# A change to a kernel

A Trainium2 kernel in Tile. Each change is traced through the code before it is run; then its result is given, and at the end why.

## The inputs

From the reference program:

~~~python
D_MODEL = 1024
BATCH = 1
SEQ = 1024
DEPTH = 1
DEC_BATCH = 8
DEC_SEQ = 1
PAST_LEN = 1024
PAGE_SIZE = 128
HEAD_DIM = 64
NSA_HEADS = 8
NSA_KV_HEADS = 2
NSA_REP = NSA_HEADS // NSA_KV_HEADS
CMP_LEN = 32
CMP_STRIDE = 16
SEL_LEN = 64
SEL_TOPK = 16
WINDOW = 512
Q_BLOCK = 128
ROPE_THETA = 10000.0
GDN_HEADS = 4
GDN_DK = 128
GDN_DV = 128
CONV_W = 4
GDN_CHUNK = 64
NSA_Q_W = NSA_HEADS * HEAD_DIM
NSA_KV_W = NSA_KV_HEADS * HEAD_DIM
GDN_QK_W = GDN_HEADS * GDN_DK
GDN_V_W = GDN_HEADS * GDN_DV
GDN_CONV_CH = 2 * GDN_QK_W + GDN_V_W
MIX_W = NSA_Q_W + GDN_V_W
IN_W = NSA_Q_W + 6 * NSA_KV_W + 3 * NSA_HEADS + GDN_CONV_CH + GDN_V_W + 2 * GDN_HEADS
_FF_RAW = -(-8 * D_MODEL // 3)
D_FF = -(-_FF_RAW // 256) * 256
NEG = -1e30
SEL_BONUS = 1e4
EPS = 1e-6
kernel_name = 'hybrid_nsa_gdn_decode_step'
F32 = jnp.float32
_drawn_inputs = setup_inputs
def setup_inputs(seed: int = 0) -> dict:
    key = jax.random.key(seed)
    ks = jax.random.split(key, 20)
    n_pages = PAST_LEN // PAGE_SIZE
    n_pool = DEC_BATCH * n_pages * 5 // 4
    w_buf = min(WINDOW, PAST_LEN)
    G, dh = NSA_KV_HEADS, HEAD_DIM
    nrm = jax.random.normal
    page_table = jax.random.permutation(ks[0], n_pool)[:DEC_BATCH * n_pages].reshape(DEC_BATCH, n_pages).astype(jnp.int32)
    return {
        'x_prompt': nrm(ks[1], (BATCH, SEQ, D_MODEL), F32),
        'x_sample': nrm(ks[2], (DEC_BATCH, DEC_SEQ, D_MODEL), F32),
        'cache_nsa_kv': nrm(ks[3], (DEPTH, n_pool, PAGE_SIZE, 4, G, dh), F32),
        'cache_nsa_win': nrm(ks[4], (DEPTH, DEC_BATCH, w_buf, 2, G, dh), F32),
        'state_gdn_S': 0.1 * nrm(ks[5], (DEPTH, DEC_BATCH, GDN_HEADS, GDN_DK, GDN_DV), F32),
        'state_gdn_conv': nrm(ks[6], (DEPTH, DEC_BATCH, CONV_W - 1, GDN_CONV_CH), F32),
        'page_table': page_table,
        'norm_mix': 1.0 + 0.02 * nrm(ks[7], (DEPTH, D_MODEL), F32),
        'w_in': nrm(ks[8], (DEPTH, D_MODEL, IN_W), F32) * D_MODEL ** -0.5,
        'nsa_cmp_pe': 0.1 * nrm(ks[9], (DEPTH, 2, CMP_LEN, dh), F32),
        'nsa_cmp_w': nrm(ks[10], (DEPTH, 2, CMP_LEN, dh, dh), F32) * (CMP_LEN * dh) ** -0.5,
        'gdn_conv_w': 0.5 * nrm(ks[11], (DEPTH, CONV_W, GDN_CONV_CH), F32),
        'gdn_a_log': jnp.log(jax.random.uniform(ks[12], (DEPTH, GDN_HEADS), F32, 1.0, 16.0)),
        'gdn_dt_bias': jnp.log(jnp.expm1(jax.random.uniform(ks[13], (DEPTH, GDN_HEADS), F32, 0.001, 0.1))),
        'gdn_norm': 1.0 + 0.02 * nrm(ks[14], (DEPTH, GDN_DV), F32),
        'w_out': nrm(ks[15], (DEPTH, MIX_W, D_MODEL), F32) * MIX_W ** -0.5,
        'norm_ffn': 1.0 + 0.02 * nrm(ks[16], (DEPTH, D_MODEL), F32),
        'w_gate_up': nrm(ks[17], (DEPTH, D_MODEL, 2 * D_FF), F32) * D_MODEL ** -0.5,
        'w_down': nrm(ks[18], (DEPTH, D_FF, D_MODEL), F32) * D_FF ** -0.5,
        'norm_final': 1.0 + 0.02 * nrm(ks[19], (D_MODEL,), F32),
    }
def setup_inputs(seed=0):
    import zlib
    import numpy as np
    out = dict(_drawn_inputs(seed))
    spreads = {}
    factors = {'gdn_norm': 6.652, 'norm_ffn': 4.133, 'norm_final': 2.824}
    for name, (base, spread) in spreads.items():
        noise = np.random.default_rng([zlib.crc32(name.encode()), seed]).standard_normal(out[name].shape)
        drawn = base * np.exp(spread * noise) if base else spread * noise
        out[name] = __import__('jax').numpy.asarray(drawn.astype(out[name].dtype))
    for name, factor in factors.items():
        out[name] = (out[name] * factor).astype(out[name].dtype)
    return out
~~~

## The kernel

This version passes the check below. Parts that the changes do not touch are left out, as marked.

~~~python
from contextlib import ExitStack
from itertools import chain
import numpy as np
import concourse.bass as bass
import concourse.tile as tile
from concourse import mybir
from concourse._compat import with_exitstack
F32 = mybir.dt.float32
F32R = mybir.dt.float32r
BF = mybir.dt.bfloat16
I32 = mybir.dt.int32
AF = mybir.ActivationFunctionType
OP = mybir.AluOpType
AX = mybir.AxisListType
D = 1024
T = 1024
# ... lines 17 to 69 left out
def hybrid_step(ctx, tc, A, O):
    nc = tc.nc
    mm, tr = nc.tensor.matmul, nc.tensor.transpose
    V, S, G = nc.vector, nc.scalar, nc.gpsimd
# ... lines 74 to 83 left out
    def pool(name, bufs=1, side="left", space=None):
# ... lines 85 to 98 left out
    m_scr = dram.tile([D, NT], F32, name="m_scr")
# ... lines 100 to 114 left out
        live = [[0.0, None, g] for g in streams]
# ... lines 116 to 130 left out
        V.tensor_tensor(l, src, h.bitcast(F32), op=OP.subtract)
# ... lines 132 to 155 left out
    be = mp.tile([128, 9, 4], F32, name="be")
# ... lines 157 to 174 left out
    def softplus(pool, x, shape):
        e = pool.tile(shape, F32, name="spe")
        V.scalar_tensor_tensor(e, x, -1.0, x, op0=OP.mult, op1=OP.max)
        S.activation(e, e, AF.Exp, scale=-1.0)
        s1, z2, r1 = (pool.tile(shape, F32, name=n) for n in ("sp1", "sp2", "spr"))
        V.tensor_scalar(s1, e, 2.0, None, op0=OP.add)
        V.reciprocal(s1, s1)
        V.tensor_tensor(s1, s1, e, op=OP.mult)
        V.tensor_tensor(z2, s1, s1, op=OP.mult)
# ... lines 184 to 186 left out
        V.scalar_tensor_tensor(r1, r1, 1.0, s1, op0=OP.add, op1=OP.mult)
        V.tensor_scalar(e, x, 0.0, None, op0=OP.max)
        V.scalar_tensor_tensor(r1, r1, 2.0, e, op0=OP.mult, op1=OP.add)
# ... lines 190 to 193 left out
    def conv_channels(start, pc, xh, xl):
# ... lines 195 to 206 left out
        for m in (4, 5, 6, 7, 8, 9, 10, 11, 0, 1, 2, 3):
# ... lines 208 to 217 left out
            S.activation(acc, raw[:, 0:T], AF.Copy, scale=tap[:, 0:1])
# ... lines 219 to 257 left out
    def in_proj(left):
# ... lines 259 to 267 left out
        def load(px, ts):
            out = []
            for t in ts:
                src, n, c0 = tokens(t)
                x = px.tile([128, D], F32, name="x", bufs=9)
# ... lines 273 to 275 left out
        def normalise(px, xt):
            v = px.tile([128, 3], F32, name="v")
            V.memset(v, 1.0)
            for i, (n, c0, x) in enumerate(xt):
                sq = px.tile([128, D], F32, name="xsq", bufs=1)
                S.activation(sq[:n], x[:n], AF.Square, accum_out=v[:n, i:i + 1])
            m = len(xt)
            V.tensor_scalar(v[:, :m], v[:, :m], 1.0 / D, EPS, op0=OP.mult, op1=OP.add)
# ... lines 284 to 308 left out
        def weights(pw, cols, ncol, loaded=None, raw8=None):
            wh, wl = [], []
            for k in range(8):
# ... lines 312 to 316 left out
                S.activation(h[:, :ncol], raw[:, :ncol], AF.Copy, scale=gain[:, k:k + 1])
# ... lines 318 to 482 left out
    def gating(gp):
# ... lines 484 to 489 left out
        S.activation(be, gab[:, :, 28:32], AF.Exp, scale=-1.0)
        V.tensor_scalar(be, be, 1.0, None, op0=OP.add)
        V.reciprocal(be, be)
        V.tensor_scalar(nbe, be[:, :8], -1.0, None, op0=OP.mult)
        gf = ga[:, :8].rearrange("p c h -> p (c h)")
        p = bank("gd")
        mm(p[:, 0:32], lhsT=uinc, rhs=gf, start=True, stop=True)
        mm(p[:, 32:64], lhsT=ones, rhs=gf, start=True, stop=True)
# ... lines 498 to 502 left out
        V.tensor_tensor(kgs, pt, gc, op=OP.subtract)
# ... lines 504 to 506 left out
    HB = [128, 4, 128]
    def sumsq(gw, pv, tag):
        sq = gw.tile(HB, F32, name="sq", bufs=1)
        S.activation(sq, pv, AF.Square)
        ss = gw.tile([128, 4], F32, name=tag + "ss")
        V.tensor_reduce(out=ss, in_=sq, op=OP.add, axis=AX.X)
        V.tensor_scalar(ss, ss, EPS, None, op0=OP.add)
        return rsqrt(gw, ss, [128, 4], tag)
# ... lines 515 to 594 left out
            Y, XTn, Xn, Z = tiles("Y"), tiles("XTn"), tiles("Xn"), tiles("Z")
# ... lines 596 to 699 left out
        V.tensor_tensor(aq, p, aq, op=OP.mult)
# ... lines 701 to 703 left out
    def scan_output(gw, out, c, qg, aq, vn, S0, zt):
# ... lines 705 to 710 left out
        sq = gw.tile(HB, F32, name="sq", bufs=1)
        S.activation(sq, p, AF.Square)
        os_ = gw.tile([128, 4], F32, name="oss")
        V.tensor_reduce(out=os_, in_=sq, op=OP.add, axis=AX.X)
# ... lines 715 to 825 left out
    def small_streams(cw, cst, start, done, tail):
# ... lines 827 to 840 left out
        with pool("rs", 1, "right") as op:
# ... lines 842 to 942 left out
    def score_maxima(aw, st, q, g, i):
# ... lines 944 to 949 left out
        for br, nm, n, k0 in ((0, "c", 64, 0), (1, "s", nk, 0), (2, "w", nw_, w0)):
            full = n - n % 512
            pieces = [(a, 512) for a in range(0, full, 512)] + ([(full, n - full)] if n > full else [])
            for y, (a, w) in enumerate(pieces):
                per = min(4, 512 // w)
                for h0 in range(0, 4, per):
# ... lines 956 to 978 left out
                    for h in range(per):
                        S.activation(pv[:, h], pv[:, h], AF.Exp, bias=nb[:, y, br, h0 + h:h0 + h + 1],
                                     accum_out=sm[:, y, br, h0 + h:h0 + h + 1])
# ... lines 982 to 1009 left out
        V.tensor_tensor(sm, sm, pw.bitcast(F32), op=OP.mult)
        s1, t1, z2, r1 = (aw.tile(sh, F32, name=n) for n in ("s1", "t1", "z2", "r1"))
        V.tensor_scalar(s1, sm, 1.0, None, op0=OP.add)
# ... lines 1013 to 1015 left out
        V.tensor_tensor(z2, t1, t1, op=OP.mult)
# ... lines 1017 to 1023 left out
        V.scalar_tensor_tensor(r1, r1, 1.0, t1, op0=OP.add, op1=OP.mult)
# ... lines 1025 to 1084 left out
    def sample_gdn_body(gw):
# ... lines 1086 to 1095 left out
        sq = gw.tile([128, 64], F32, name="sg_sq", bufs=1)
        csf = cs[:, 0:8].rearrange("p m b -> p (m b)")
        V.tensor_tensor(sq, csf, csf, op=OP.mult)
        p = bank("g")
        mm(p[:, 0:64], lhsT=ones, rhs=sq, start=True, stop=True)
        ss = gw.tile([128, 64], F32, name="sg_ss", bufs=1)
        V.tensor_scalar(ss, p[:, 0:64], EPS, None, op0=OP.add)
        yield 0.6, 3.0
        rs = rsqrt(gw, ss, [128, 64], "sg")
        V.tensor_scalar(rs[:, 0:32], rs[:, 0:32], 128 ** -0.5, None, op0=OP.mult)
        kq = gw.tile([128, 2, 4, 8], F32, name="sg_kq", bufs=1)
        V.tensor_tensor(kq.rearrange("p a h b -> p (a h b)"), csf, rs, op=OP.mult)
        q_, k_ = kq[:, 0], kq[:, 1]
        qk = gw.tile([128, 4, 8], F32, name="sg_qk", bufs=1)
        V.tensor_tensor(qk, q_, k_, op=OP.mult)
# ... lines 1111 to 1137 left out
        V.tensor_tensor(vn, vn, bt, op=OP.mult)
        V.tensor_tensor(o, pv[:, :, 0], eg, op=OP.mult)
        V.tensor_tensor(qk, qk, vn, op=OP.mult)
        V.tensor_tensor(o, o, qk, op=OP.add)
# ... lines 1142 to 1156 left out
        sq = gw.tile([128, 32], F32, name="sg_sq2", bufs=1)
        of = o.rearrange("p h b -> p (h b)")
        V.tensor_tensor(sq, of, of, op=OP.mult)
        p = bank("g")
        mm(p[:, 0:32], lhsT=ones, rhs=sq, start=True, stop=True)
        ss = gw.tile([128, 32], F32, name="sg_ss2", bufs=1)
        V.tensor_scalar(ss, p[:, 0:32], 1.0 / 128, EPS, op0=OP.mult, op1=OP.add)
        ro = rsqrt(gw, ss, [128, 32], "so")
        V.tensor_tensor(of, of, ro, op=OP.mult)
        S.activation(zs, zs, AF.Silu)
        V.scalar_tensor_tensor(o, o, nw, zs, op0=OP.mult, op1=OP.mult)
# ... lines 1168 to 1171 left out
    def sample_attention_body(cw, cst, sa, sw):
# ... lines 1173 to 1199 left out
        S.activation(gt, gab[:8, 8, :24], AF.Exp, scale=-1.0)
        V.tensor_scalar(gt, gt, 1.0, None, op0=OP.add)
# ... lines 1202 to 1210 left out
        for grp in range(2):
# ... lines 1212 to 1279 left out
            def soft(k, a, b):
                V.tensor_reduce(out=nb[:, k:k + 1], in_=Sc[:, a:b], op=OP.max, axis=AX.X, negate=True)
                S.activation(Sc[:, a:b], Sc[:, a:b], AF.Exp, bias=nb[:, k:k + 1], accum_out=sm[:, k:k + 1])
# ... lines 1283 to 1374 left out
        at.tiles, at.pool = H, hp
        return at
    def residual(op, hT):
        for t in range(9):
            n, c0 = (128, 128 * t) if t < 8 else (NB, T)
            raw = op.tile([128, D], F32, name="xraw", bufs=1)
            ld(raw[:n], xp[c0:c0 + n] if t < 8 else xs)
            x = op.tile([128, D], F32R, name="xr", bufs=1)
# ... lines 1383 to 1450 left out
    def norm_stats(op, hT, r, c):
# ... lines 1452 to 1454 left out
        S.activation(acc[:, :n0], hT(0, t0), AF.Square)
        yield
        sq = []
        for m in range(1, 9):
            if m < 8:
                sq.append(op.tile([128, 384], F32, name="mraw", bufs=2))
                S.activation(sq[-1][:, :n0], hT(m, t0), AF.Square)
            if m > 1:
                (V if m % 2 == 0 or c == 2 else G).tensor_tensor(acc[:, :n0], acc[:, :n0], sq[m - 2][:, :n0], op=OP.add)
# ... lines 1464 to 1470 left out
        for x, a, n in pieces(c):
            V.tensor_scalar(v[:n, x:x + 1], p[:n, x:x + 1], 1.0 / D, EPS, op0=OP.mult, op1=OP.add)
# ... lines 1473 to 1496 left out
    def token_sums(hT, B, hp, tw):
# ... lines 1498 to 1507 left out
        for n in ("T3", "T2", "T1"):
# ... lines 1509 to 1518 left out
        yield from parts("T1", ha[:, :, n1])
# ... lines 1520 to 1529 left out
    def gu_raw(gw, k2, cols, slot=None):
# ... lines 1531 to 1538 left out
        (eng or V).tensor_tensor(l, src, h.bitcast(F32), op=OP.subtract)
    def pair_tiles(gw, ht, u, slots=range(7)):
# ... lines 1541 to 1545 left out
    def plain_weights(gw, j, dst, slots, eng=None):
# ... lines 1547 to 1619 left out
    ORDER = ("X", (0, 0)), ("V", "T3"), ("X", "T2"), ("Y", (1, 0)), ("X", "T1"), ("V", "T4"), ("X", (1, 1))
# ... lines 1621 to 1687 left out
    def combo(pools, b, x, shape, dtype=F32R):
        name = SLOT[b]
        return pools[name[0] == "T"].tile(shape, dtype, name=name + "hl"[x])
# ... lines 1691 to 1697 left out
    def group_build(pools, r, g, C, spare=None):
# ... lines 1699 to 1703 left out
        def part(step, b, src):
            def hi():
                c = combo(pools, b, g % 2, [128, 2, 2, HN])
# ... lines 1707 to 1719 left out
        if spare is not None:
# ... lines 1721 to 1729 left out
            part(11, "T1", t1)
# ... lines 1731 to 1744 left out
        part(14, "T1", b11)
        part(18, "T3", b12)
        part(22, "T2", b22)
        part(28, "T4", b21)
        return run(plan, 36)
    def down_raw(gw, v):
        raw = gw.tile([128, 4, 256], F32, name=f"q{9 - v % 2}")
        g, m = v // 4, v % 4
        ld(raw, A['w_down'][0, 128 + 512 * g:640 + 512 * g, 256 * m:256 * m + 256].rearrange("(k p) c -> p k c", p=128))
        return [raw[:, 2 * k:2 * k + 2, 128 * x:128 * x + 128] for x in range(2) for k in range(2)]
    def down_tiles(gw, tw, v):
        t = [(tw if x == 13 else gw).tile([128, 2, 2, 256], F32R, name=f"q{x}")
             for x in ((13, 11, 12, 10) if v % 2 else (4, 5, 6, 7))[:2 if straight(v // 4) else 4]]
        return [t[n // 2][:, n % 2] for n in range(4 if straight(v // 4) else 7)]
    def straight_pair(C, w, acc, m, prep):
        for x in range(2):
            for h in range(2):
                p = ps_now[0].tile([128, 2, 512], F32, name="Z", bufs=4)[:, :, :258]
                for q in range(2):
                    for k2 in range(2):
                        bh, bl = C[k2, h]
                        for k in range(2):
                            c = slice(128 * k, 128 * k + 128)
                            for j, (y, b) in enumerate(((0, bh), (0, bl), (1, bh))):
                                mm(p[:, q], lhsT=w[2 * x + k2][:, y, c], rhs=b[:, k, 258 * q:258 * q + 258],
                                   start=k2 == 0 and k == 0 and j == 0, stop=k2 == 1 and k == 1 and j == 2)
                        next(prep, None)
                a = acc(m + x, slice(HN * h, HN * h + HN)).rearrange("p (q n) -> p q n", q=2)
                V.tensor_tensor(a, a, p, op=OP.add)
    def down_pair(C, w, acc, m, prep, first):
        banks = {}
        for n, (tag, b) in enumerate(ORDER):
            new = tag not in banks
            if new:
                banks[tag] = ps_now[0].tile([128, 2, 512], F32, name="Z", bufs=4)
            p = banks[tag][:, :, :258]
            bh, bl = C[b]
            for q in range(2):
                for k in range(2):
                    c = slice(128 * k, 128 * k + 128)
                    for j, (x, y) in enumerate(((0, bh), (0, bl), (1, bh))):
                        mm(p[:, q], lhsT=w[n][:, x, c], rhs=y[:, k, 258 * q:258 * q + 258],
                           start=new and k == 0 and j == 0, stop=k == 1 and j == 2, skip_group_check=True)
                if not q:
                    next(prep, None)
            m1, h = ((0, 0), (1, 1), (1, 0), (0, 0), (1, 1), (1, 0), (0, 1))[n]
            a = acc(m + m1, slice(HN * h, HN * h + HN)).rearrange("p (q n) -> p q n", q=2)
            if first and n in (0, 1, 2, 6):
                S.copy(a, p)
            else:
                V.tensor_tensor(a, a, p, op=OP.add)
            next(prep, None)
    def last_weights(gw, pools):
        gs, wd = [], []
        gf = combo(pools, "T1", 1, [128, D], F32)
        ld(gf, _ap(A['norm_final'], 0, [[0, 128], [1, D]]))
        for x, j in enumerate((0, 21)):
            for dst, b, src in ((gs, ((0, 0), "T3")[x], g_scr[j]),
                                (wd, ("T2", (1, 0))[x], A['w_down'][0, 128 * j:128 * j + 128])):
                n = src.shape[-1]
                raw = gw.tile([128, n], F32, name=f"q{2 * x + (dst is wd)}")
                ld(raw, src)
                t = combo(pools, b, 1, [128, 2, n])
                S.copy(t[:, 0], raw)
                V.tensor_tensor(t[:, 1], raw, t[:, 0].bitcast(F32), op=OP.subtract)
                dst.append((t[:, 0], t[:, 1]))
                yield
        yield gs, wd, gf
    def last_down(fw, pools, acc, gs, wd, gf):
        for t in range(9):
            c0 = 128 * t if t < 8 else NT - 128
            y = combo(pools, ("T4", (1, 1))[t % 2], 1, [128, D], F32)
            p = ps_now[0].tile([128, 1024], F32, name="Y", bufs=3)
            for hf in range(2):
                cc = slice(512 * hf, 512 * hf + 512)
                for m in range(4 * hf, 4 * hf + 4):
                    mm(p[:, 128 * m:128 * m + 128], lhsT=acc(m, slice(c0, c0 + 128)), rhs=ident, is_transpose=True,
                       start=m == 4 * hf, stop=False)
                for n, (gh, gl_) in enumerate(gs):
                    h, l = wd[n]
# ... lines 1825 to 1831 stand in the diff
            V.tensor_scalar(u, ss, -0.5, None, op0=OP.mult)
# ... lines 1833 to 1842 stand in the diff
    mix_stack.close()
    with tail, pool("hn") as hp, pool("gw") as gw:
        gff = gw.tile([128, 8], F32, name="gff")
        ld(gff, _ap(A['norm_ffn'], 0, [[1, 128], [128, 8]]))
        B = {(k, n): [hp.tile([128, 4, HN], F32R, name=f"b{k}{n}{x}") for x in "hl"] for k in range(2) for n in range(2)}
        with pool("psc", space=PSUM) as ps:
            psum_phase(ps, mm=4, Y=2)
            S, V, G = InOrder(tc, S), InOrder(tc, V), InOrder(tc, G)
            op = oq
            wo, mix, wraw = last_out
            wraw.append(out_raw(op, 4, gw, 12))
            w0 = [gw.tile([128, 2, 512], F32R, name=f"q{x}") for x in range(4)]
            p0 = plain_weights(gw, 0, w0, (8, 7))
            next(p0)
            n2 = CUTS[2][1]
            cut = slice(CUTS[2][0], NT)
            norm = [norm_ffn(op, hT, rn, B, gff, c) for c in range(3)]
            raws = [mix_raw(op, 2, k, ("mraw", "sqo")[k // 2]) for k in range(4)]
            next(norm[0])
            banks = []
            NE = 5
            for m in range(NE):
                if m > 1:
                    wo.append(out_weights(op, m, wraw[m - 2], gw, ((4, 5), (6, 9), (10, 11))[m - 2], (V, G)[m % 2]))
                banks.append(bank("g" if m % 3 == 2 else "mm")[:, :n2])
                out_part(banks[m], wo[m], mix, range(4), n2)
            def mixes(ks):
                for k in ks:
                    h = op.tile([128, 384], F32R, name="mh", bufs=8)
                    l = op.tile([128, 384], F32R, name="ml", bufs=8)
                    split(h[:, :n2], l[:, :n2], raws[k][:, :n2])
                    mix.append((k, h, l))
            for x in range(3):
                next(norm[0])
            mixes((0, 1))
            next(norm[0])
            mixes((2, 3))
            for _ in norm[0]:
                pass
            next(norm[1])
            stats = norm_stats(op, hT, rn, 2)
            keep = Stores()
            for m in range(8):
                if m >= NE:
                    banks.append(bank("g" if m % 3 == 2 else "mm")[:, :n2])
                out_part(banks[m], wo[m], mix, range(4, 8) if m < NE else range(8), n2)
                V.tensor_tensor(hT(m, cut), hT(m, cut), banks[m], op=OP.add)
                keep.flush()
                keep.put(h_scr[m][:, cut], hT(m, cut))
                next(stats)
                if m < 2:
                    wo.append(out_weights(op, m + 5, eng=(V, G)[m]))
                elif m == 2:
                    wo.append(out_weights(op, 7, None, gw, (4, 5), G))
                next(norm[1], None)
                if m > 2:
                    next(p0, None)
            keep.flush()
            for x in norm[0], norm[1], p0:
                for _ in x:
                    pass
            s0, s1 = (ring(gw, "si", 10, [128, NT]) for _ in range(2))
            w1 = [gw.tile([128, 2, 512], F32R, name=f"q{x}") for x in (4, 5, 6, 9)]
            p1 = plain_weights(gw, 21, w1, (7, 8))
            todo, pools = [], [hp]
            def last_norm():
                next(stats)
                yield
                yield from p1
                next(norm[2])
                yield
                yield from norm[2]
                op_stack.close()
                pools.append(tail.enter_context(pool("tw", 1, "right")))
                todo.append(token_sums(hT, B, hp, pools[1]))
            early = last_norm()
            def before():
                for _ in range(3):
                    next(early, None)
            def after():
# ... lines 1923 to 1930 left out
            sums, tw = todo[0], pools[1]
# ... lines 1932 to 1945 left out
        with pool("psd", space=PSUM) as ps:
# ... lines 1947 to 1957 left out
            for u in range(20):
# ... lines 1959 to 1963 left out
                else:
# ... lines 1965 to 1968 left out
                    prep = both(pair_weights(w_next, *a[0]), group_build(pools, gr, 0, C[0], spare))
# ... lines 1970 to 1977 left out
        with pool("psf", space=PSUM) as ps:
# ... lines 1979 to 1982 left out
            for v in range(20):
# ... lines 1984 to 1990 left out
                if i == 0:
                    if g in (0, 2):
                        res = [combo(pools, b, 1, [128, 2, NT], F32) for b in ("T4", "T1")]
# ... lines 1994 to 1996 left out
                    if g < 4:
                        build = group_build(pools, group_raw(gw, g + 1), g + 1, C[g + 1])
                    else:
                        build = last_weights(gw, pools)
# ... lines 2001 to 2018 left out
        with pool("pse", space=PSUM) as ps:
            psum_phase(ps)
            last_down(gw, pools, acc, *[x for x in last if x][0])
# ... lines 2022 to 2042 left out
~~~

## The check

Each version is built for the chip and then run in the instruction-level simulator with its race detector on. The run must end, and the outputs must be finite and agree with the reference within bounds. A version can fail by a data race, a semaphore race, a deadlock, NaN or inf, wrong values, a read of memory that it has not written, or a refusal by the build. The simulator fills memory that was never written with NaN and refuses most reads of bytes that still belong to an earlier tile. Tile gives a tile its slot at its first write; tiles of one tag take their slots in the order in which the code first writes them, while other ready work may be reordered; a deadlock over slots is found when the kernel is built.

## Change 1, to the kernel above

~~~diff
--- before.py
+++ after.py
@@ -1825,7 +1825,9 @@
                     for k, (a, b) in enumerate(((gh, h), (gh, l), (gl_, h))):
                         mm(p[:, cc], lhsT=a[:, c0:c0 + 128], rhs=b[:, cc], start=False, stop=n == 1 and k == 2)
             ss = fw.tile([128, 1], F32, name="yss", bufs=2)
-            S.activation(y, p, AF.Square, accum_out=ss)
+            sq = combo(pools, "T1", 1, [128, D], F32)
+            S.activation(sq, p, AF.Square, accum_out=ss)
+            V.tensor_tensor(y, p, gf, op=OP.mult)
             V.tensor_scalar(ss, ss, 1.0 / D, EPS, op0=OP.mult, op1=OP.add)
             rs, v, u = (fw.tile([128, 1], F32, name="rs_" + x + "y") for x in "ytu")
             V.tensor_scalar(rs.bitcast(I32), ss.bitcast(I32), -0.5, 1597463007.0, op0=OP.mult, op1=OP.add)
@@ -1833,10 +1835,12 @@
             for _ in range(3):
                 V.scalar_tensor_tensor(v, rs, u, rs, op0=OP.mult, op1=OP.mult)
                 V.scalar_tensor_tensor(rs, v, 1.5, rs, op0=OP.add, op1=OP.mult)
-            V.scalar_tensor_tensor(y, p, rs, gf, op0=OP.mult, op1=OP.mult)
             if t < 8:
+                S.activation(y, y, AF.Copy, scale=rs)
                 ld(y_p[0, c0:c0 + 128], y)
             else:
+                S.activation(y[:, :512], y[:, :512], AF.Copy, scale=rs)
+                V.tensor_scalar(y[:, 512:], y[:, 512:], rs, None, op0=OP.mult)
                 ld(y_s[:, 0], y[120:128])
     tail = ExitStack()
     hT, rn, oq, op_stack, last_out = mixers(tail)
~~~

### Trace

1. The hunks, in order.
   - Hunk 1 allocates `sq = combo(pools, "T1", 1, [128, D], F32)` on every token block. The Square of `p` now goes to `sq` with its sum in `ss`. VectorE then writes `y = p * gf` before the statistics.
   - Hunk 2 drops the VectorE operation that applied `rs` and `gf` together. For `t < 8`, ScalarE scales `y` in place by `rs`. For `t == 8`, ScalarE scales columns 0 to 511 and VectorE scales columns 512 to 1023.

2. Values first: is the result still the same? Before, `y = (p * rs) * gf`; after, `y = (p * gf) * rs`. This differs only in rounding. `ss` still accumulates the squares of `p`, not of `p * gf`, since the Square reads `p`. Both halves at `t == 8` cover 1024 columns once. The values close.

3. Are the operands legal? `V.tensor_tensor(y, p, gf, op=OP.mult)` has one PSUM input and one SBUF input, and the Trainium skill's page "PSUM — Partial Sum Buffer" limits VectorE to one PSUM tensor input. `p` spans 1024 fp32, or two banks, as in the old read. `scale=rs` is a [128, 1] per-partition operand, the same form as `scale=tap[:, 0:1]`. `rs` is written by the Newton loop before either scale reads it. Nothing is refused here.

4. Is the shared PSUM read ordered? ScalarE's Square and VectorE's product both read the banks of `p`. Simultaneous reads by two engines would collide, but Tile's bank tracking serializes same-bank pairs of two engines within a tensor. That suspicion ends at this tracking.

5. Is the in-place `y` ordered? ScalarE reads `y` after VectorE's product, and the store `ld(y_p[0, c0:c0 + 128], y)` reads it after the scale. All of these accesses are to one tracked tile. At `t == 8` the two writers touch disjoint halves, and the store of rows 120 to 127 depends on both. No race follows.

6. Which slot does `sq` take? `combo` is printed: `name = SLOT[b]`, then `pools[name[0] == "T"].tile(shape, dtype, name=name + "hl"[x])`. The call passes no `bufs`. The two pools are `pool("hn")`, with default `bufs=1`, and `pool("tw", 1, "right")`, so either way the tag has one slot. The value of `SLOT["T1"]` is left out, but the same `b` and the same `x` give the same name.

7. Who else holds that tag? `last_weights` has `gf = combo(pools, "T1", 1, [128, D], F32)`, loaded there with `norm_final`. Its arguments `"T1"` and `1` are identical to those of `sq`. So `gf` and every `sq` share one slot of 4096 bytes per partition, and `gf` is first written before any `sq`.

8. When is `gf` released? A tile's release depends on all its accessors. The readers are `V.tensor_tensor(y, p, gf, op=OP.mult)` at `t = 0, 1, ..., 8`. The last is at `t = 8`, after the first write of `sq` at `t = 0` in the code.

9. First trip, `t = 0`: the Square needs the slot of `gf` for `sq`, so it waits for the release, hence for the product at `t = 8`. The product at `t = 0` does not read `sq`, so it might run ahead. Does that free the slot? No, since eight more readers remain.

10. Middle trip, `t = 3`: `p = ps_now[0].tile([128, 1024], F32, name="Y", bufs=3)` has three slots, held by `t = 0, 1, 2`. The `p` of `t = 3` needs the release of the `p` of `t = 0`, one of whose accessors is the blocked Square. Thus no transpose or matmul of `t = 3` starts.

11. Last trip, `t = 8`: its product with `gf` needs a `p` that lies behind the stalled `p` of `t = 3`. The cycle is: Square(0) waits for the release of `gf`, which waits for product(8), which waits for `p`(8), then the `Y` slots, then Square(0). Reordering cannot break it, as every edge is a slot or data edge. In-order issue on `S` and `V` only adds to it: `ss` also comes from Square(0).

12. Could `gf` instead be silently overwritten, giving wrong values? That would need a slot handed over before its tile's last accessor, and the release rule excludes it. `y` uses `"T4"` and `(1, 1)` with index 1, as before, and each is released after its store.

13. Weighing: values, operands, PSUM ordering and the split at `t == 8` all hold. The certain fault is `sq` taking the one-slot tag of the live `gf`. The forecast is that slot allocation cannot proceed and the build finds a deadlock, before any simulation.

Verdict before the run: it deadlocks (chance of passing: 3 in 100).

### Result

The version deadlocked.

~~~text
DeadlockException: Deadlock detected!
Tile T1l_19410 (needed by I-19411, InstActivation from kernel.py::65) is waiting for a slot of tag 'T1l' (without tag= or offset=, a tile's tag is its name) of pool 'tw' (bufs=1); all of that tag's slots are held by T1l_19025.
Tile Y_19508 (needed by I-19509, InstMatmult from kernel.py::1821) is waiting for a slot of tag 'Y' (without tag= or offset=, a tile's tag is its name) of pool 'pse' (bufs=3); all of that tag's slots are held by Y_19388, Y_19428, Y_19468.
If the tiles on a line above must be live at the same time, raise bufs= for their tag or give some of them another tag.
  line 2043, in kernel: with tile.TileContext(nc) as tc:
~~~

## Trying a fix

Steps 7 to 11 found this. T1l_19410 is the first `sq`, needed by the Square I-19411, and T1l_19025 is `gf`. Y_19388, Y_19428 and Y_19468 are `p` at `t = 0, 1, 2`; Y_19508, needed by I-19509, is `t = 3`. `sq` needs a tag without a live tile.

~~~diff
--- before.py
+++ after.py
@@ -1826,5 +1826,5 @@
                         mm(p[:, cc], lhsT=a[:, c0:c0 + 128], rhs=b[:, cc], start=False, stop=n == 1 and k == 2)
             ss = fw.tile([128, 1], F32, name="yss", bufs=2)
-            sq = combo(pools, "T1", 1, [128, D], F32)
+            sq = combo(pools, "T1", 0, [128, D], F32)
             S.activation(sq, p, AF.Square, accum_out=ss)
             V.tensor_tensor(y, p, gf, op=OP.mult)
~~~

Index 0 gives the tag `T1h`, used by groups with even `g`; the last, `g = 4`, is consumed before `last_down`, and `last_weights` and `y` use only index 1. Nothing reads `sq`, so each Square releases it. Its 4096 bytes are below the 8256 of a group tile, so the space likely stays the same. The risk is a left-out holder of `T1h`, or a second fault in the new scaling of `y`; both look small. Chance of passing: 92 in 100.

The patched version passed the check.

The run confirms that the build finds slots for every tile and that the outputs hold in the simulator; the patched version was not run on a chip. The patch cures the fault: `sq` leaves the tag of the live `gf`. It gives up nothing of the change. The Square could also go to `y`, as before the change, since the product then overwrites it.

## Why change 1 failed

The rule that decides the case is Tile's: a slot passes on only after all accessors of its tile. In `combo` the tag follows from the second and third arguments, `b` and `x`, alone, so the new name `sq` gives no new slot. Before the change the Square wrote `y`, whose tags `last_weights` does not use, and `gf` was the only tile of its tag in this loop.

On a chip. The build stops while the instructions are being ordered, so no program exists and nothing reaches a chip.

The trace in hindsight. Steps 6 to 11 decided it, and the message confirms both halves, the wait for the `T1l` slot and the wait for a `Y` slot. Two details are false, and neither changes the verdict. Step 7 gives the shared slot as 4096 bytes per partition, but a slot is sized to the largest tile of its tag, and `res` takes `combo(pools, b, 1, [128, 2, NT], F32)` for `"T1"` as well, which is 8256 bytes with `NT` at 1032. Step 9 lets the product at `t = 0` run ahead of the Square, but by the bank tracking of step 4 it waits behind the Square, since both read the banks of `p`. Step 6 left `SLOT["T1"]` open; the message settles the tag as `T1l` in pool `tw`. Step 4's ordering of the two readers of `p` and step 2's values were not reached by the failing build; the patched version keeps those lines and passes in the simulator.

To carry over. When a change adds a tile through a helper that builds its tag from arguments, work out the tag and its `bufs`. Where earlier tiles of that tag fill its slots, check that at least one of them can be released without any of its remaining accesses waiting, directly or through other work, for the new tile.
